# A change to a kernel

A Trainium2 kernel in raw Bass. Each change is traced through the code before it is run; then its result is given, and at the end why.

## The inputs

From the reference program:

~~~python
D_MODEL = 1024
BATCH = 1
SEQ = 256
DEPTH = 1
DEC_BATCH = 1
DEC_SEQ = 1024
PAST_LEN = 128
GLA_HEADS = 4
GLA_DK = D_MODEL // 8
GLA_DV = D_MODEL // 4
GLA_QK_W = GLA_HEADS * GLA_DK
GLA_V_W = GLA_HEADS * GLA_DV
GLA_RANK = 16
GLA_TAU = 16.0
GLA_CHUNK = 64
DILATED_GROUPS = ((128, 1), (512, 4), (2048, 16))
N_GROUPS = len(DILATED_GROUPS)
ATT_HEADS = 4
ATT_HD = 128
ATT_W = N_GROUPS * ATT_HEADS * ATT_HD
ATT_OUT_W = ATT_HEADS * ATT_HD
ATT_QBLOCK = 64
NEG_INF = -1e30
D_FF = 4 * D_MODEL
PLE_DIM = 256
RMS_EPS = 1e-6
IN_SIZES = (GLA_QK_W, GLA_QK_W, GLA_V_W, GLA_V_W, GLA_RANK, GLA_RANK,
            ATT_W, ATT_W, ATT_W, D_MODEL, D_MODEL)
D_IN = sum(IN_SIZES)
kernel_name = "hybrid_gla_dilated_attn_encoder"
_drawn_inputs = setup_inputs
def setup_inputs(seed: int = 0) -> dict:
    key = jax.random.key(seed)
    ks = jax.random.split(key, 24)
    f32 = jnp.float32
    def nrm(k, shape, scale):
        return jax.random.normal(k, shape, f32) * scale
    def gain(k, shape):
        return 1.0 + 0.05 * jax.random.normal(k, shape, f32)
    return {
        "x_prompt": nrm(ks[0], (BATCH, SEQ, D_MODEL), 1.0),
        "x_sample": nrm(ks[1], (DEC_BATCH, DEC_SEQ, D_MODEL), 1.0),
        "p_prompt": nrm(ks[2], (DEPTH, BATCH, SEQ, PLE_DIM), 1.0),
        "p_sample": nrm(ks[3], (DEPTH, DEC_BATCH, DEC_SEQ, PLE_DIM), 1.0),
        "norm_mix_g": gain(ks[4], (D_MODEL,)),
        "w_in": nrm(ks[5], (D_MODEL, D_IN), D_MODEL ** -0.5),
        "gla_wa2_f": nrm(ks[6], (GLA_RANK, GLA_QK_W), GLA_RANK ** -0.5),
        "gla_ba_f": nrm(ks[7], (GLA_QK_W,), 0.1),
        "gla_wa2_b": nrm(ks[8], (GLA_RANK, GLA_QK_W), GLA_RANK ** -0.5),
        "gla_ba_b": nrm(ks[9], (GLA_QK_W,), 0.1),
        "gla_norm_g": gain(ks[10], (GLA_DV,)),
        "attn_qnorm_g": gain(ks[11], (N_GROUPS, ATT_HD)),
        "attn_knorm_g": gain(ks[12], (N_GROUPS, ATT_HD)),
        "w_branch_a": nrm(ks[13], (GLA_V_W, D_MODEL), GLA_V_W ** -0.5),
        "w_branch_b": nrm(ks[14], (ATT_OUT_W, D_MODEL), ATT_OUT_W ** -0.5),
        "w_out": nrm(ks[15], (D_MODEL, D_MODEL), D_MODEL ** -0.5),
        "norm_mlp_g": gain(ks[16], (D_MODEL,)),
        "w_mlp1": nrm(ks[17], (D_MODEL, D_FF), D_MODEL ** -0.5),
        "w_mlp2": nrm(ks[18], (D_FF, D_MODEL), D_FF ** -0.5),
        "norm_ple_g": gain(ks[19], (D_MODEL,)),
        "w_ple_gate": nrm(ks[20], (D_MODEL, D_MODEL), D_MODEL ** -0.5),
        "w_ple_proj": nrm(ks[21], (PLE_DIM, D_MODEL), PLE_DIM ** -0.5),
    }
def setup_inputs(seed=0):
    import zlib
    import numpy as np
    out = dict(_drawn_inputs(seed))
    spreads = {}
    factors = {'gla_ba_f': 5.698,
     'gla_ba_b': 5.756,
     'gla_norm_g': 3.433,
     'attn_qnorm_g': 8.0,
     'attn_knorm_g': 8.0,
     'norm_ple_g': 26.935}
    for name, (base, spread) in spreads.items():
        noise = np.random.default_rng([zlib.crc32(name.encode()), seed]).standard_normal(out[name].shape)
        drawn = base * np.exp(spread * noise) if base else spread * noise
        out[name] = __import__('jax').numpy.asarray(drawn.astype(out[name].dtype))
    for name, factor in factors.items():
        out[name] = (out[name] * factor).astype(out[name].dtype)
    return out
~~~

## The kernel

This version passes the check below. Parts that the changes do not touch are left out, as marked.

~~~python
from contextlib import ExitStack
import concourse.bass as bass
from concourse import mybir
ALU = mybir.AluOpType
ACT = mybir.ActivationFunctionType
F32 = mybir.dt.float32
FR = mybir.dt.float32r
U8 = mybir.dt.uint8
I32 = mybir.dt.int32
P = 128
MAP_BYTES = 212832
EPS = 1e-6
# ... lines 13 to 20 left out
        self.before, self.per, self.n = self.n, per, 0
# ... lines 22 to 25 left out
def encoder(nc, a, out_p, out_s):
# ... lines 27 to 80 left out
    with ExitStack() as ctx:
# ... lines 82 to 196 left out
        banks = ctx.enter_context(nc.psum_tensor("banks", [P, 8, 512], F32))
        bank = [banks[:, i, :] for i in range(8)]
# ... lines 199 to 237 left out
        evac = sem("evac")
# ... lines 239 to 242 left out
        x_sumsq, x_r, x_norm, x_tr, x_high, x_low = (
            sem("x_sumsq", 0), sem("x_r", 0), sem("x_norm", 0), sem("x_tr", 0), sem("x_high", 0), sem("x_low", 0))
# ... lines 245 to 258 left out
        lr_high = sem("lr_high", 0)
# ... lines 260 to 702 left out
        def _(pool):
# ... lines 704 to 733 left out
            def store_gate(n, zrow, rows, stored):
                pool.wait_ge(evac, slab_chunks(n + 1) + 1)
# ... lines 736 to 977 left out
            for t in range(KT):
# ... lines 979 to 986 left out
                if t < KT - 1:
                    pool.wait_ge(evac, slab_chunks(N_C2 + t + 1) + 1)
# ... lines 989 to 1077 left out
        def _(pe):
            def ready(n, c):
                if c == 0:
                    pe.wait_ge(w_split, n + 2)
                pe.wait_ge(evac, slab_chunks(n - 1) + c + 2)
# ... lines 1083 to 1234 left out
            def gla_steps(h, tick):
                t_lr = T_LR if h else T_LR_0
                if tick in t_lr:
                    d = t_lr.index(tick)
                    if d == 0:
                        pe.wait_ge(wa2_split, 2 * h + 3)
                        pe.wait_ge(gate_ready, 3 * h + 1)
                        if h == 0:
                            pe.wait_ge(evac, 4)
# ... lines 1244 to 1250 left out
                    if j == 0:
                        pe.wait_ge(prep_d, 6 * h + 7)
                    else:
                        pe.wait_ge(a_ready, 10 * h + j + 1)
                        pe.wait_ge(kdn_ready, 9 * h + j + 1)
                    fw, bw = slice(j * P, j * P + P), slice((NT - 1 - j) * P, (NT - j) * P)
                    for d in range(2):
                        mm = nc.tensor.matmul(bank[3][:, d * P:d * P + P], ar[:, K_ROW[d], fw], ar[:, Q_ROW[d], fw],
                                              start=True, stop=True, skip_group_check=True)
                    if j not in ENDS[0]:
                        mm = nc.tensor.transpose(bank[3][:, 2 * P:3 * P], ar[:, E_ROW[0], fw], ident[:])
                    if j not in ENDS[1]:
                        mm = nc.tensor.transpose(bank[3][:, 3 * P:4 * P], ar[:, E_ROW[1], bw], ident[:])
                    mm.then_inc(pre_done, 1)
                if tick == T_OUT + 11:
                    pe.wait_ge(osq_sum, h + 2)
                    pe.wait_ge(s_ready, STATES * h + STATES + 1)
                    for c, (t0, tw) in enumerate(CHUNKS):
                        nc.tensor.matmul(bank[3 + c][:, 0:tw], ones_r[:], oq_parts[:, t0:t0 + tw],
                                         start=True, stop=True).then_inc(oss_done, 1)
                if tick == T_GLA - 4:
                    prelude(0)
                j, at_ = divmod(tick - T_GLA, GSTEP)
                if not 0 <= j < NT:
                    return
                jb = NT - 1 - j
                if at_ == 1:
                    if j < NT - 1:
                        pe.wait_ge(kdn_ready, 9 * h + j + 2)
                    if j == 0:
                        pe.wait_ge(gv_loaded, 32 * h + 32)
                        pe.wait_ge(prt_read, 30 * h + 31)
                        pe.wait_ge(o_read, 30 * h + 31)
                        pe.wait_ge(y_read, 2 * h + 3)
                    else:
                        pe.wait_ge(s_ready, STATES * h + states_to(j) + 1)
                    for d, tile in ((0, j), (1, jb)):
                        if j not in ENDS[d]:
                            nc.tensor.matmul(bank[4 + d][:, 0:DV], kdn[:, j % 2, d, :], keyvals(tile),
                                             start=True, stop=True).then_inc(u_done, 1)
                    pe.wait_ge(a_ready, 10 * h + j + 2)
                    if 1 <= j <= 5:
                        pe.wait_ge(go_copied, outputs_to(5) * h + outputs_to(j) + 1)
                    elif j > 5:
                        pe.wait_ge(go_added, 10 * h + 2 * (j - 5) + 1)
                    for v in range(2):
                        mm = nc.tensor.matmul(bank[6][:, v * P:v * P + P], keyvals(j)[:, v * P:v * P + P],
                                              amat[:, j % 2, :], start=v == 0, stop=v == 1 and j in BEGINS[0],
                                              skip_group_check=True)
                    if j in BEGINS[0]:
                        mm.then_inc(o_done, 1)
                    for d, tile in ((0, j), (1, jb)):
                        if j not in BEGINS[d]:
                            for v in range(2):
                                mm = nc.tensor.matmul(bank[6 + d][:, v * P:v * P + P], state[:, d, j % 2, v * P:v * P + P],
                                                      ar[:, Q_ROW[d], tile * P:tile * P + P],
                                                      start=d == 1 and v == 0, stop=v == 1, skip_group_check=True)
                            mm.then_inc(o_done, 1)
                    if j + 1 < NT:
                        prelude(j + 1)
# ... lines 1311 to 1316 stand in the diff
                        pe.wait_ge(y_read, 3)
                    for s in range(steps_to(tick), steps_to(tick + 1)):
                        t, c, k = s // 24, s % 24 // 8, s % 8
                        if h == 0 and s < 8:
                            continue
                        if k == 0:
                            if c == 0:
                                pe.wait_ge(w_split, N_HEAD + t + 1 + h * SLOTS + 1)
                            pe.wait_ge(evac, slab_chunks(N_HEAD + t - 1) + c + 1 + h * (3 * SLOTS) + (0 if h == 0 and t == 0 else 1))
                        mm = steps(w_slot(N_HEAD + t + h * SLOTS), c, k, k + 1, KT, act_hi, act_lo)
                        if k == 7:
                            mm.then_inc(mm_done, 1)
                    for g in range(3):
                        unit_steps(h, g, tick - 24 * (3 + 3 * g))
                    gla_steps(h, tick)
            for j in range(REST):
                whole(N_REST + j, (N_REST + j) % 2, KT, act_hi, act_lo)
            with pe.Fori(0, KT) as j:
                n = N_C1 + 2 * j
                whole(n, N_C1 % 2, KT, act_hi, act_lo, lambda c: pe.wait_ge(c_low, 8 * c + 13))
                whole(n + 1, (N_C1 + 1) % 2, 4, ob_hi, ob_lo, lambda c: pe.wait_ge(c_low, 5))
            def column_sum(c, row):
                t0, tw = CHUNKS[c]
                return nc.tensor.matmul(bank[c][:, 0:tw], ones[:], row[:, t0:t0 + tw],
                                        start=True, stop=True, skip_group_check=True)
            def out_tile(i, e, last):
                n = N_C2 + e + 2 * i
                xt = x_row(e).rearrange("p (n d) -> p n d", d=P)
                def transposed_x_in():
                    pe.wait_ge(xn_loaded[e], VAL_STORED + 32 * i + 32)
                    pe.wait_ge(xt_read, 6 * i + 3 * e + 1)
                    for c, (t0, tw) in enumerate(CHUNKS):
                        for q in range(tw // P):
                            mm = nc.tensor.transpose(bank[3 + c][:, q * P:q * P + P], xt[:, t0 // P + q, :], ident[:])
                        mm.then_inc(xt_done, 1)
                if not last and e == 0:
                    transposed_x_in()
                for c, (t0, tw) in enumerate(CHUNKS):
                    if not last and e and c == 1:
                        transposed_x_in()
                    ready(n, c)
                    pe.wait_ge(m_low, (11, 19, 25)[c])
                    if last:
                        if c == 0:
                            pe.wait_ge(xn_loaded[e], VAL_STORED + 32 * i + 32)
                        for q in range(tw // P):
                            nc.tensor.matmul(bank[c][:, q * P:q * P + P], xt[:, t0 // P + q, :], ident[:],
                                             start=q == 0, stop=False, skip_group_check=True)
                    steps((N_C2 + e) % 2, c, 0, KT, KT, act_hi, act_lo, first=not last).then_inc(mm_done, 1)
            with pe.Fori(0, KT // 2 - 1) as i:
                for e in range(2):
                    out_tile(i, e, False)
            out_tile(KT // 2 - 1, 0, False)
            out_tile(KT // 2 - 1, 1, True)
            def s_product(g):
                i, q, m = product(g)
                if unsplit(g):
                    pe.wait_ge(sw_sum, sums_of(g) + 1)
                else:
                    pe.wait_ge(sw_low, splits(g) + 1)
                if g < 2:
                    pe.wait_ge(evac, slab_chunks(N_D - 1) + g + 3)
# ... lines 1379 to 1512 left out
        def _(act):
            A = nc.scalar.activation
            own = Chain()
            def split_high(n, slot, width=1024):
                act.wait_ge(w_loaded, 16 * n + 32)
                act.wait_ge(mm_done, slab_chunks(n - 1) + 1)
                A(w_hi[:, slot, 0:width], w_raw[:, 0:width], ACT.Copy).then_inc(w_high, 1)
            def chunk_done(n, c):
                act.wait_ge(mm_done, slab_chunks(n) + c + 2)
            lr = w_raw[:].rearrange("p (k n) -> p k n", n=P)
            act.dma_start(pr[0:KT, 0, 0:P], a["norm_mix_g"].rearrange("(k p) -> k p", p=P)).then_inc(g_mix_loaded, 16)
            act.dma_start(lr[:, :, 32:64], w_in[:, :, C_LR:C_LR + 2 * RANK]).then_inc(w_loaded, 32)
            done = []
            def squares(t, before):
                act.wait_ge(x_loaded[t], 16)
                if before:
                    act.wait_ge(x_sumsq, before)
                A(x_sq[:], x_in[:, t, :], ACT.Square, accum_out=ssx[:, t:t + 1]).then_inc(x_sumsq, 1)
            def x_highs(c, k0, k1):
                t0, tw = CHUNKS[c]
                for k in range(k0, k1):
                    q = c * KT + k
                    act.wait_ge(x_tr, x_turned(q))
                    A(act_hi[:, k, t0:t0 + tw], bank[3 + q % 5][:, 0:tw], ACT.Copy, scale=g_mix[:, k:k + 1]
                      ).then_inc(x_high, 1)
            def values_high(b, e):
                act.wait_ge(val_loaded[b % 2][e], (16, 32)[b % 2] * (b // 2 + 1))
                k = slice(HALF_K * e, HALF_K * e + HALF_K)
                A(val_hi[b % 2][:, k, :], val_raw[b % 2][:, k, :], ACT.Copy).then_inc(val_high, 1)
            def values_out(i):
                act.wait_ge(val_done, value_done(i))
                if i == 0:
                    act.wait_ge(x_sumsq, 7)
                    act.wait_ge(x_sumsq_d, 3)
                if i >= 5:
                    act.wait_ge(val_stored[i % 5], 16 * (i // 5))
                A(val_out[:, i % 5, :], bank[value_bank(i)][:], ACT.Copy).then_inc(val_evac, 1)
            for before, t in enumerate((0, 1, 2, 3)):
                squares(t, before)
            act.wait_ge(g_turned, 1)
            A(g_mix[:], bank[0][:, 0:KT], ACT.Copy).then_inc(g_turned, 1)
            act.wait_ge(g_turned, 2)
            values_high(0, 0)
            x_highs(0, 0, KT)
            values_high(0, 1)
            squares(4, 4)
            squares(6, 5)
            squares(8, 6)
            for i in range(3):
                values_out(i)
            x_highs(1, 0, 5)
            act.wait_ge(primed, 2)
            act.wait_ge(w_zero, 2)
            act.wait_ge(w_loaded, 32)
            A(w_hi[:, 0, :], w_raw[:], ACT.Copy).then_inc(w_high, 1)
            values_out(3)
            x_highs(1, 5, KT)
            values_out(4)
            x_highs(2, 0, 5)
            act.wait_ge(w_loaded, 48)
            A(w_hi[:, 1, :], w_raw[:], ACT.Copy).then_inc(w_high, 1)
            values_out(5)
# ... lines 1575 to 1580 stand in the diff
            for c, (t0, tw) in enumerate(CHUNKS):
                act.wait_ge(mm_done, (2, 4, 5)[c])
                if c == 0:
                    act.wait_ge(x_sumsq, 7)
                A(ar[0:32, 2, t0:t0 + tw], bank[1 + c][32:64, 0:tw], ACT.Copy).then_inc(lr_high, 1)
                act.wait_ge(x_norm, 8 + c + 1)
                for r0 in (0, 64):
                    A(lowrank[r0:r0 + 32, t0:t0 + tw], ar[0:32, 3, t0:t0 + tw], ACT.Copy).then_inc(lr_high, 1)
            act.wait_ge(evac, 4)
            act.wait_ge(const_dve, 2)
            def unit_steps(h, g, tau):
                u = 3 * h + g
                kz, qz = (z[:, 3 * (g % 2) + i, :] for i in range(2))
                t_sq, t_fold, t_cp, t_low, t_ss, t_r, t_norm = UNIT_TICKS if g else UNIT_TICKS_0 if h else UNIT_TICKS_FIRST
                if tau in t_sq:
                    e = t_sq.index(tau)
                    act.wait_ge(evac, slab_chunks(N_HEAD + 2 * g + 1 + e) + h * (3 * SLOTS) + 1)
                    if g == 0 and e == 0:
                        act.wait_ge(const_pool, 2)
                        act.wait_ge(head_done, h + 1)
                    act.wait_ge(sq_low, max(2 * u + e, 1))
                    if e == 1 and g == 0:
                        act.wait_ge(oa_stored, 32 * h + 16)
                        if h == 0:
                            for stored in val_stored:
                                act.wait_ge(stored, VAL_STORED)
                    A(ar[:, SQ_ROW[e], :], (kz, qz)[e], ACT.Square).then_inc(sq_made, 1)
                if tau in t_cp:
                    e = t_cp.index(tau)
                    act.wait_ge(sq_folded, 4 * u + 2 * e + 3)
                    act.wait_ge(ss_done, 3 * u + 1)
                    A(sq_parts[64 * e:64 * e + 32, 0, :], ar[0:32, SQ_ROW[e], :], ACT.Copy).then_inc(sq_ready, 1)
                for c, (t0, tw) in enumerate(CHUNKS):
                    if tau != t_r[c]:
                        continue
                    act.wait_ge(ss_done, 3 * u + c + 2)
                    if c == 0:
                        act.wait_ge(qk_ready, 2 * u + 1)
                    A(ar[:, 1, t0:t0 + tw], bank[(3, 4, 7)[c]][:, 0:tw], ACT.Ln, bias=eps[:], scale=1.0 / P).then_inc(ln_done, 1)
                    if c == 2:
                        act.wait_ge(ln_done, 3 * u + 4)
                        A(ar[:, 1, :], ar[:, 1, :], ACT.Exp, scale=-0.5).then_inc(r_ready, 1)
                b, at_ = divmod(tau - T_BLOCK - 2, BSTEP)
                if at_ == 0 and 0 <= b < BLK:
                    act.wait_ge(max_done, 10 * u + b + 2)
                    c0, c1 = key_columns(g, b)
                    A(pr[:, b % 2, c0:c1], pr[:, b % 2, c0:c1], ACT.Exp, bias=st[:, b:b + 1], scale=-1.0,
                      accum_out=st[:, BLK + b:BLK + b + 1]).then_inc(exp_done, 1)
                b, at_ = divmod(tau - T_BLOCK - 2 - BSTEP, BSTEP)
                if at_ == 0 and 0 <= b < BLK:
                    act.wait_ge(prt_done, 10 * u + b + 2)
                    if b >= 2:
                        act.wait_ge(pv_done, 10 * u + b)
                    w_ = P * len(pieces(g, b))
                    A(prt[:, b % 2, 0:w_], bank[5][:, 0:w_], ACT.Copy).then_inc(prt_read, 1)
            def gla_steps(h, tick):
                t_y, t_exp, t_ln = (T_Y, T_EXP, T_LN) if h else (T_Y_0, T_EXP_0, T_LN_0)
                if (h == 0 and tick == T_WA2_0) or (h + 1 < H and tick == T_WA2):
                    n = h if tick == T_WA2_0 else h + 1
                    act.wait_ge(head_loaded, 64 * (n + 1))
# ... lines 1641 to 1689 left out
                if tick == T_OUT + 12:
                    act.wait_ge(oss_done, 3 * h + 4)
                    for c, (t0, tw) in enumerate(CHUNKS):
                        A(ar[:, 10, t0:t0 + tw], bank[3 + c][:, 0:tw], ACT.Ln, bias=eps[:], scale=1.0 / DV).then_inc(act_own, 1)
                        act.wait_ge(act_own, own.value())
                    A(ar[:, 10, :], ar[:, 10, :], ACT.Exp, scale=-0.5).then_inc(gate_ready, 1)
                if tick == T_GLA - 3:
                    decayed(0)
                j, at_ = divmod(tick - T_GLA, GSTEP)
                if 0 <= j < NT and at_ == 3 and j + 2 < NT:
                    decayed(j + 1)
                j, at_ = divmod(tick - T_GLA - 3, GSTEP)
                if 0 <= j < 5 and at_ == 0:
                    if j == 0:
                        act.wait_ge(prep_d, 6 * h + 7)
                        act.wait_ge(ob_stored, 16 * h + 16)
                        act.wait_ge(gate_stored, 48 * h + 32)
                    for d, tile in ((0, j), (1, NT - 1 - j)):
                        if d and j in BEGINS[1]:
                            continue
                        act.wait_ge(o_done, OUTPUTS * h + output_at(d, j) + 2)
                        A(o_gla[:, :, tile * P:tile * P + P], bank[6 + d][:, 0:DV].rearrange("p (v t) -> p v t", v=2),
                          ACT.Copy).then_inc(go_copied, 1)
            def row_free(h, t):
                if t == 0:
                    act.wait_ge(o_done, OUTPUTS * h + 1)
                elif t == 1:
                    act.wait_ge(head_done, h + 1)
                    if h == 0:
                        act.wait_ge(prep_d, 3)
                elif t < 4:
                    act.wait_ge(gate_stored, 48 * h + 16)
                    if h == 0:
                        act.wait_ge(prep_d, t + 2)
                elif t < 6:
                    act.wait_ge(scores_done, 30 * h + 11)
                elif t < 8:
                    act.wait_ge(scores_done, 30 * h + 21)
                elif t == 8:
                    act.wait_ge(sq_low, 6 * h + 7)
                elif t == 9:
                    act.wait_ge(pv_done, 30 * h + 31)
                elif t == 10:
                    act.wait_ge(ob_ready, h + 2)
                elif t == 11:
                    act.wait_ge(gate_stored, 48 * h + 48)
                else:
                    act.wait_ge(prep_d, 6 * h + 7)
            for h in range(H):
                for tick in range(TICKS + 1):
                    if tick in EVACUATED:
                        t, c = EVACUATED[tick]
                        if c == 0:
                            row_free(h, t)
                        t0, tw = CHUNKS[c]
                        chunk_done(N_HEAD + t + h * SLOTS, c)
                        dst, src = work[:, Z_OF[t], t0:t0 + tw], bank[c][:, 0:tw]
                        if 2 <= t < 6:
                            dst = by_residue(work[:, Z_OF[t], :], t // 2, c)
                            src = src.rearrange("p (l r) -> p r l", r=dst.shape[1])
# ... lines 1750 to 1757 stand in the diff
                            if i % NT in (2, 3) and i < (VBLOCKS - 1) * NT:
                                values_high(i // NT + 1, i % NT - 2)
                            unit_steps(0, 0, STAGE + i)
                            gla_steps(0, STAGE + i)
                    if tick in SPLIT:
                        n = N_HEAD + SPLIT[tick] + 1 + h * SLOTS
                        split_high(n, w_slot(n))
                    for g in range(3):
                        unit_steps(h, g, tick - 24 * (3 + 3 * g))
                    gla_steps(h, tick)
            for j in range(REST):
                split_high(N_REST + j + 1, (N_REST + j + 1) % 2)
                if j == 0:
                    act.wait_ge(head_done, H + 1)
                for c, (t0, tw) in enumerate(CHUNKS):
                    chunk_done(N_REST + j, c)
                    if j == 2 and c == 0:
                        act.wait_ge(row_stored[j - 2], 16)
                    A(REST_ROWS[j][:, t0:t0 + tw], bank[c][:, 0:tw], ACT.Copy).then_inc(evac, 1)
                    if j == REST - 1:
                        if c == 0:
                            act.wait_ge(oa_loaded, 16 * KT)
                        for k in range(KT):
                            A(act_hi[:, k, t0:t0 + tw], merged[:, k, t0:t0 + tw], ACT.Copy).then_inc(c_high, 1)
                if j == REST - 2:
                    act.wait_ge(ob_loaded, 64)
                    for k in range(4):
                        A(ob_hi[:, k, :], work[:, 4 + k, :], ACT.Copy).then_inc(c_high, 1)
            def merged_high(c, k):
                t0, tw = CHUNKS[c]
                act.wait_ge(m_done, 3 * k + c + 2)
                A(act_hi[:, k, t0:t0 + tw], merged[:, k, t0:t0 + tw], ACT.Copy).then_inc(m_high, 1)
            def gates_sigmoid(j):
                for e in range(2):
                    act.wait_ge(g_loaded, VAL_STORED + 32 * j + 32)
                    A(work[:, 16 + e, :], work[:, 16 + e, :], ACT.Sigmoid).then_inc(g_sig, 1)
            with act.Fori(0, KT - 1) as j:
                n = N_C1 + 2 * j
                split_high(n + 1, (N_C1 + 1) % 2, 512)
                gates_sigmoid(j)
                split_high(n + 2, N_C1 % 2)
            split_high(N_C2 - 1, (N_C2 - 1) % 2, 512)
            chunk_done(N_C2 - 2, 0)
            for k in range(KT - 1):
                merged_high(0, k)
            gates_sigmoid(KT - 1)
            chunk_done(N_C2 - 2, 1)
            for k in range(3):
                merged_high(1, k)
            split_high(N_C2, N_C2 % 2)
            for k in range(3, KT - 1):
                merged_high(1, k)
            merged_high(0, KT - 1)
            chunk_done(N_C2 - 2, 2)
            for k in range(KT - 1):
                merged_high(2, k)
            merged_high(1, KT - 1)
            merged_high(2, KT - 1)
            act.wait_ge(m_low, 3 * KT + 1)
            def piece_high(m, a):
# ... lines 1818 to 1841 left out
            def out_tile(t):
# ... lines 1843 to 1847 left out
                act.wait_ge(evac, slab_chunks(n + 1) + 1)
# ... lines 1849 to 1867 left out
            for c, (t0, tw) in enumerate(CHUNKS):
                act.wait_ge(mm_done, slab_chunks(N_D - 1) + c + 2)
                A(work[:, KT - 1, t0:t0 + tw], bank[c][:, 0:tw], ACT.Copy).then_inc(evac, 1)
                act.wait_ge(evac, slab_chunks(N_D - 1) + c + 2)
# ... lines 1872 to 2083 left out
                    y_out(i, c)
            for c in range(1, 3):
                y_out(KT - 1, c)
                act.wait_ge(yt_read, 3 * (KT - 1) + c + 1)
                store_chunk(nc.scalar, KT - 1, c)
        @block.vector
        def _(dve):
            v_ = nc.vector
            own = Chain()
            def split_low(n, slot, width=1024):
                dve.wait_ge(w_high, n + 2)
                v_.tensor_tensor(w_lo[:, slot, 0:width], w_raw[:, 0:width], w_hi[:, slot, 0:width].bitcast(F32),
                                 ALU.subtract).then_inc(w_split, 1)
            def chunk_done(n, c):
                dve.wait_ge(mm_done, slab_chunks(n) + c + 2)
            lr = w_raw[:].rearrange("p (k n) -> p k n", n=P)
            v_.memset(lr[:, :, 0:32], 0.0).then_inc(w_zero, 1)
            v_.memset(lr[:, :, 64:P], 0.0).then_inc(w_zero, 1)
            def squares(t, before):
                dve.wait_ge(x_loaded[t], 16)
                if before:
                    dve.wait_ge(x_sumsq_d, before)
                v_.tensor_tensor_reduce(out=x_sq2[:], in0=x_in[:, t, :], in1=x_in[:, t, :], scale=1.0, scalar=0.0,
                                        op0=ALU.mult, op1=ALU.add, accum_out=ssx[:, t:t + 1]).then_inc(x_sumsq_d, 1)
            def normed_x(g):
                dve.wait_ge(x_r, g + 1)
                for t in (2 * g, 2 * g + 1):
                    v_.tensor_scalar(x_in[:, t, :], x_in[:, t, :], rx[:, t:t + 1], None, ALU.mult).then_inc(x_norm, 1)
            def x_lows(c, k0, k1):
                t0, tw = CHUNKS[c]
                for k in range(k0, k1):
                    q = c * KT + k
                    dve.wait_ge(x_high, x_part(q))
                    v_.scalar_tensor_tensor(out=act_lo[:, k, t0:t0 + tw], in0=bank[3 + q % 5][:, 0:tw],
                                            scalar=g_mix[:, k:k + 1], in1=act_hi[:, k, t0:t0 + tw].bitcast(F32),
                                            op0=ALU.mult, op1=ALU.subtract).then_inc(x_low, 1)
            def values_low(b, e):
                dve.wait_ge(val_high, value_part(2 * b + e))
                k = slice(HALF_K * e, HALF_K * e + HALF_K)
                v_.tensor_tensor(val_lo[b % 2][:, k, :], val_raw[b % 2][:, k, :], val_hi[b % 2][:, k, :].bitcast(F32),
                                 ALU.subtract).then_inc(val_low, 1)
            normed_x(0)
            normed_x(1)
            values_low(0, 0)
            x_lows(0, 0, 4)
            x_lows(0, 4, KT)
            values_low(0, 1)
            squares(5, 0)
            squares(7, 1)
            normed_x(2)
            normed_x(3)
            squares(9, 2)
            x_lows(1, 0, 5)
            dve.wait_ge(primed, 2)
            lr_w = w_hi[:, 0, :].rearrange("p (k n) -> p k n", n=P)
            dve.wait_ge(w_high, 2)
            v_.tensor_tensor(lr_w[:, :, 64:96], lr[:, :, 32:64], lr_w[:, :, 32:64].bitcast(F32), ALU.subtract
                             ).then_inc(w_split, 1)
            x_lows(1, 5, KT)
# ... lines 2143 to 2148 stand in the diff
            dve.wait_ge(dve_own, own.value())
            dve.wait_ge(const_dma, 80)
            v_.tensor_scalar(g_k[:], g_k[:], -(P ** -0.5), None, ALU.mult).then_inc(const_dve, 1)
            for c, (t0, tw) in enumerate(CHUNKS):
                dve.wait_ge(lr_high, 3 * c + 1)
                if c == 0:
                    dve.wait_ge(x_sumsq_d, 3)
                v_.tensor_tensor(ar[0:32, 3, t0:t0 + tw], bank[1 + c][0:32, 0:tw], ar[0:32, 2, t0:t0 + tw], ALU.add
                                 ).then_inc(x_norm, 1)
                dve.wait_ge(lr_high, 3 * c + 3)
                v_.tensor_tensor(lowrank[32:64, t0:t0 + tw], ar[0:32, 3, t0:t0 + tw], lowrank[0:32, t0:t0 + tw].bitcast(F32),
                                 ALU.subtract).then_inc(evac, 1)
            def unit_steps(h, g, tau):
                u = 3 * h + g
                kz, qz = (z[:, 3 * (g % 2) + i, :] for i in range(2))
                t_sq, t_fold, t_cp, t_low, t_ss, t_r, t_norm = UNIT_TICKS if g else UNIT_TICKS_0 if h else UNIT_TICKS_FIRST
                for i in range(4):
                    if tau != t_fold[i]:
                        continue
                    e = i // 2
                    if i % 2 == 0:
                        dve.wait_ge(sq_made, 2 * u + e + 2)
                        v_.tensor_tensor(ar[0:64, SQ_ROW[e], :], ar[0:64, SQ_ROW[e], :], ar[64:P, SQ_ROW[e], :], ALU.add).then_inc(sq_folded, 1)
                        dve.wait_ge(sq_folded, 4 * u + 2 * e + 2)
                        continue
                    v_.tensor_tensor(ar[0:32, SQ_ROW[e], :], ar[0:32, SQ_ROW[e], :], ar[32:64, SQ_ROW[e], :], ALU.add).then_inc(sq_folded, 1)
                    dve.wait_ge(sq_folded, 4 * u + 2 * e + 3)
                if tau in t_low:
                    e = t_low.index(tau)
                    dve.wait_ge(sq_ready, 2 * u + e + 2)
                    v_.tensor_tensor(sq_parts[64 * e + 32:64 * e + 64, 0, :], ar[0:32, SQ_ROW[e], :],
                                     sq_parts[64 * e:64 * e + 32, 0, :].bitcast(F32), ALU.subtract).then_inc(sq_low, 1)
                if tau == T_BIAS:
                    if g == 0:
                        dve.wait_ge(const_pool, 2)
                        v_.tensor_copy(slope[:], slopes[:, 3 * h:3 * h + 3]).then_inc(dve_own, 1)
                        dve.wait_ge(dve_own, own.value())
                    dve.wait_ge(max_done, 10 * u + 1)
                    v_.tensor_scalar(bias_w[:], dist_w[:], slope[:, g:g + 1], None, ALU.mult).then_inc(dve_own, 1)
                    dve.wait_ge(dve_own, own.value())
                    if g:
                        v_.tensor_scalar(bias_b[:], dist_2[:], slope[:, g:g + 1], None, ALU.mult).then_inc(dve_own, 1)
                        dve.wait_ge(dve_own, own.value())
                b, at_ = divmod(tau - T_BLOCK - 1, BSTEP)
                if at_ == 0 and 0 <= b < BLK:
                    if g == 2 and b == 8:
                        dve.wait_ge(max_done, 10 * u + b + 1)
                        v_.tensor_scalar(bias_b[:], dist_8[:], slope[:, g:g + 1], None, ALU.mult).then_inc(dve_own, 1)
                        dve.wait_ge(dve_own, own.value())
                    dve.wait_ge(scores_done, 10 * u + b + 2)
                    if b == 0:
                        dve.wait_ge(stt_done, 2 * h + g + 1)
                        dve.wait_ge(prt_done, 10 * u + 1)
                    if b >= 2:
                        dve.wait_ge(prt_done, 10 * u + b)
                    c0, c1 = key_columns(g, b)
                    bias = bias_b[:] if window(g, b) is None else bias_w[:, c0:c1]
                    if c1 - c0 == 192:
                        outside = slice(0, 64) if c0 else slice(192, 256)
# ... lines 2208 to 2337 left out
                    v_.tensor_tensor(ar[0:64, 10, :], ar[0:64, 10, :], ar[64:P, 10, :], ALU.add).then_inc(dve_own, 1)
                    dve.wait_ge(dve_own, own.value())
                    dve.wait_ge(o_done, OUTPUTS * h + OUTPUTS + 1)
                    v_.tensor_copy(oq_parts[0:64, :], ar[0:64, 10, :]).then_inc(dve_own, 1)
                    dve.wait_ge(dve_own, own.value())
                    v_.tensor_tensor(oq_parts[64:P, :], ar[0:64, 10, :], oq_parts[0:64, :].bitcast(F32), ALU.subtract
                                     ).then_inc(osq_sum, 1)
                if tick == T_OUT + 6:
                    for v in range(2):
                        dve.wait_ge(gate_ready, 3 * h + v + 2)
                        v_.tensor_tensor(ar[:, v, :], ar[:, v, :], z[:, 1 + v, :], ALU.mult).then_inc(dve_own, 1)
                        dve.wait_ge(dve_own, own.value())
                        v_.scalar_tensor_tensor(out=ar[:, v, :], in0=o_gla[:, v, :], scalar=g_gla[:, v:v + 1],
                                                in1=ar[:, v, :], op0=ALU.mult, op1=ALU.mult).then_inc(dve_own, 1)
                        dve.wait_ge(dve_own, own.value())
                if tick == T_OUT + 15:
                    dve.wait_ge(gate_ready, 3 * h + 4)
                    v_.tensor_tensor(o_gla[:, 0, :], ar[:, 0, :], ar[:, 10, :], ALU.mult).then_inc(dve_own, 1)
                    dve.wait_ge(dve_own, own.value())
                    v_.tensor_tensor(o_gla[:, 1, :], ar[:, 1, :], ar[:, 10, :], ALU.mult).then_inc(head_done, 1)
                if tick == T_GLA - 2:
                    masked(0)
                j, at_ = divmod(tick - T_GLA, GSTEP)
                if 0 <= j < NT:
                    if at_ == 1:
                        for d in range(2):
                            if j in ENDS[d]:
                                continue
                            dve.wait_ge(u_done, STATES * h + state_at(d, j) + 2)
                            if j:
                                dve.wait_ge(o_done, OUTPUTS * h + outputs_to(j) + 1)
                                dve.wait_ge(s_ready, STATES * h + states_to(j) + 1)
                            tile = j if d == 0 else NT - 1 - j
                            after, before = state[:, d, 1 - j % 2, :], state[:, d, j % 2, :]
                            if j in BEGINS[d]:
                                ins = v_.tensor_copy(after, bank[4 + d][:, 0:DV])
                            else:
                                ins = v_.scalar_tensor_tensor(out=after, in0=before, scalar=ebt[:, d, tile:tile + 1],
                                                              in1=bank[4 + d][:, 0:DV], op0=ALU.mult, op1=ALU.add)
                            ins.then_inc(s_ready, 1)
                    if at_ == 4 and j + 1 < NT:
                        masked(j + 1)
                j, at_ = divmod(tick - T_GLA - 3, GSTEP)
                if 5 <= j < NT and at_ == 0:
                    for d, tile in ((0, j), (1, NT - 1 - j)):
                        dve.wait_ge(o_done, OUTPUTS * h + output_at(d, j) + 2)
                        if j == 5:
                            dve.wait_ge(go_copied, outputs_to(5) * (h + 1) + 1)
                        o = o_gla[:, :, tile * P:tile * P + P]
                        src = bank[6 + d][:, 0:DV].rearrange("p (v t) -> p v t", v=2)
                        if d == 0 and NT - 1 - j in BEGINS[1]:
                            v_.tensor_copy(o, src).then_inc(go_added, 1)
                        else:
                            v_.tensor_tensor(o, src, o, ALU.add).then_inc(go_added, 1)
            for h in range(H):
                dve.wait_ge(head_done, h + 1)
                for p0 in (0, 64):
                    v_.tensor_copy(halves_r[p0:p0 + 64, p0:p0 + 64], ones[p0:p0 + 64, p0:p0 + 64]).then_inc(dve_own, 1)
                    v_.tensor_scalar(halves_r[p0:p0 + 64, 64 - p0:P - p0], ones[p0:p0 + 64, 0:64], 0.0, None, ALU.mult
                                     ).then_inc(dve_own, 1)
# ... lines 2398 to 2405 stand in the diff
                                values_low(b, e)
                        for i in range(NT, VBLOCKS * NT):
                            unit_steps(0, 0, STAGE + i)
                            gla_steps(0, STAGE + i)
                    if tick - 1 in SPLIT:
                        n = N_HEAD + SPLIT[tick - 1] + 1 + h * SLOTS
                        split_low(n, w_slot(n))
                    for g in range(3):
                        unit_steps(h, g, tick - 24 * (3 + 3 * g))
                    gla_steps(h, tick)
            for j in range(REST):
                split_low(N_REST + j + 1, (N_REST + j + 1) % 2)
                if j == REST - 2:
                    for k in range(4):
                        dve.wait_ge(c_high, k + 2)
                        v_.tensor_tensor(ob_lo[:, k, :], work[:, 4 + k, :], ob_hi[:, k, :].bitcast(F32), ALU.subtract
                                         ).then_inc(c_low, 1)
            q = 4
            for c, (t0, tw) in enumerate(CHUNKS):
                for k in range(KT):
                    q += 1
                    dve.wait_ge(c_high, q + 1)
                    v_.tensor_tensor(act_lo[:, k, t0:t0 + tw], merged[:, k, t0:t0 + tw],
                                     act_hi[:, k, t0:t0 + tw].bitcast(F32), ALU.subtract).then_inc(c_low, 1)
            M_HIGH = ([(0, k) for k in range(KT - 1)] + [(1, k) for k in range(KT - 1)] + [(0, KT - 1)]
                      + [(2, k) for k in range(KT - 1)] + [(1, KT - 1), (2, KT - 1)])
            def merged_low(c, k):
                t0, tw = CHUNKS[c]
                dve.wait_ge(m_high, M_HIGH.index((c, k)) + 2)
                v_.tensor_tensor(act_lo[:, k, t0:t0 + tw], merged[:, k, t0:t0 + tw],
                                 act_hi[:, k, t0:t0 + tw].bitcast(F32), ALU.subtract).then_inc(m_low, 1)
            def gated_product(j, e, c):
                n = N_C1 + 2 * j
                t0, tw = CHUNKS[c]
                gate = work[:, 16 + e, t0:t0 + tw]
                chunk_done(n + e, c)
                v_.tensor_tensor(gate, bank[c][:, 0:tw], gate, ALU.mult).then_inc(evac, 1)
                if e == 1:
                    dve.wait_ge(evac, slab_chunks(n + 1) + c + 2)
                    both = merged[:, bass.ds(j, 1), t0:t0 + tw].rearrange("p o t -> p (o t)")
                    v_.tensor_tensor(both, work[:, 16, t0:t0 + tw], gate, ALU.add).then_inc(m_done, 1)
            def merge_tile(j, last):
                n = N_C1 + 2 * j
                split_low(n + 1, (N_C1 + 1) % 2, 512)
                if last:
                    for k in range(KT - 1):
                        merged_low(0, k)
                dve.wait_ge(g_sig, 2 * j + 2)
                for c in range(3):
                    gated_product(j, 0, c)
                split_low(n + 2, N_C1 % 2)
                dve.wait_ge(g_sig, 2 * j + 3)
                for c in range(3):
                    gated_product(j, 1, c)
                    if last and c < 2:
                        for k in range(2):
                            merged_low(c + 1, k)
                        merged_low(c, KT - 1)
                        for k in range(2, KT - 1):
# ... lines 2465 to 2502 left out
            def squares_added(t):
# ... lines 2504 to 2506 left out
                for c, (t0, tw) in enumerate(CHUNKS):
                    dve.wait_ge(xt_read, 3 * t + c + 2)
                    dve.wait_ge(mm_done, slab_chunks(n) + c + 2)
                    v_.tensor_tensor(row[:, t0:t0 + tw], bank[c][:, 0:tw], row[:, t0:t0 + tw], ALU.add).then_inc(evac, 1)
# ... lines 2511 to 2873 left out
~~~

## The check

Each version is built for the chip and then run in the instruction-level simulator with its race detector on. The run must end, and the outputs must be finite and agree with the reference within bounds. A version can fail by a data race, a semaphore race, a deadlock, NaN or inf, wrong values, a read of memory that it has not written, or a refusal by the build. The simulator fills memory that was never written with NaN and refuses most reads of bytes that still belong to an earlier tile.

## Change 1, to the kernel above

~~~diff
--- before.py
+++ after.py
@@ -1311,6 +1311,7 @@
             for h in range(H):
                 for tick in range(TICKS):
                     if h == 0 and tick == 24:
+                        pe.wait_ge(evac, 4)
                         for i in range(NT, VBLOCKS * NT):
                             gla_steps(0, STAGE + i)
                             values_tile(i)
@@ -1575,6 +1576,8 @@
             x_highs(2, 5, KT)
             for i in range(6, NT):
                 values_out(i)
+                if i < 8:
+                    values_high(1, i - 6)
             for stored in val_stored:
                 act.wait_ge(stored, 32)
             act.wait_ge(const_dma, 80)
@@ -1750,8 +1753,6 @@
                         A(dst, src, ACT.Copy, scale=DK ** -0.5 if t == 6 else 1.0).then_inc(evac, 1)
                     if tick == TICKS:
                         break
-                    if h == 0 and tick in (9, 17):
-                        values_high(1, int(tick == 17))
                     if h == 0 and tick == 24:
                         for i in range(NT, VBLOCKS * NT):
                             values_out(i)
@@ -2143,6 +2144,8 @@
             x_lows(2, 0, 5)
             split_low(1, 1)
             x_lows(2, 5, KT)
+            values_low(1, 0)
+            values_low(1, 1)
             v_.memset(bias_b[:], 1.0).then_inc(dve_own, 1)
             dve.wait_ge(dve_own, own.value())
             v_.tensor_copy(ones_r[:], bias_b[:]).then_inc(dve_own, 1)
@@ -2398,8 +2401,6 @@
                     own.value()
                     dve.wait_ge(dve_own, own.value())
                 for tick in range(TICKS):
-                    if h == 0 and tick in (9, 17):
-                        values_low(1, int(tick == 17))
                     if h == 0 and tick == 24:
                         for b in range(2, VBLOCKS):
                             for e in range(2):
~~~

### Trace

1. Hunks in order.
 - PE, h = 0, tick 24: adds `pe.wait_ge(evac, 4)` before the value tiles.
 - ACT prologue: `values_high(1, i - 6)` after `values_out(6)` and `values_out(7)`. It touches val_raw[1], val_hi[1], val_loaded[1] and val_high.
 - ACT tick loop: the same two calls leave ticks 9 and 17.
 - DVE prologue: `values_low(1, 0)` and `values_low(1, 1)` after `x_lows(2, 5, KT)`. They touch val_raw[1], val_hi[1], val_lo[1], val_high and val_low.
 - DVE tick loop: the same two calls leave ticks 9 and 17.

2. Call arguments. i runs 6, 7, 8, 9, and `i < 8` gives e = 0 and e = 1. Each half is converted exactly once, as before. Shapes, dtypes and engines are unchanged, and no allocation is added.

3. Could the increment order on val_high or val_low shift? ACT issues (0,0), (0,1), (1,0), (1,1), and the later `values_high(i // NT + 1, i % NT - 2)` gives block 2 from i = 12. DVE issues (0,0), (0,1), (1,0), (1,1), then `range(2, VBLOCKS)`. Both sequences match the former ones, so `value_part(2 * b + e)` keeps its meaning.

4. Is there a cycle between ACT and DVE? DVE `values_low(1, 1)` needs ACT past `values_out(7)`, which needs val_done and val_stored[2] at 16. All 24 x_lows and both early weight splits stand ahead of it on DVE, so that input work is not held back. ACT's prologue up to `values_high(1, 1)` asks DVE only for `x_sumsq_d` 3 and w_zero, both issued earlier. ACT asks for const_pool and x_norm only afterwards. DVE's lowrank work comes later on both queues. No cycle appears in the printed lines.

5. Can val_loaded[1] reach 32 this early? `values_high(1, e)` waits for 32 * (0 + 1) = 32. The load and its guards are left out, so a guard needing tick-loop progress cannot be checked. No printed line shows such a guard.

6. Does the early write of val_hi[1] or val_lo[1] hit live input data? Before it, ACT has waited `x_tr` for every q through 23, so the transposes reading x_in are complete. DVE follows through x_high and val_high. ACT squares are covered by `x_sumsq` 7 and DVE squares by `x_sumsq_d` 3, both in `values_out(0)`. The address map is left out. An overlap with ar rows 2 and 3, written just after the prologue, cannot be excluded, but nothing printed places these buffers there.

7. Which order did the removed blocks give PE? DVE's `values_low(1, ...)` formerly stood after the three lowrank subtractions, so a PE wait on val_low for block 1 also covered bank[1 + c], c = 0..2. Now val_low can arrive before banks 1 to 3 are read. In the PE tick loop, t = 0, c = 1 waits evac for slab_chunks(N_HEAD - 1) + 2, and c = 2 waits for one more. With the lowrank slab as the first, these are 2 and 3, covering banks 1 and 2. Bank 3 needs 4.

8. The new `pe.wait_ge(evac, 4)` supplies it. evac begins at 1, as ACT's own `act.wait_ge(evac, 4)` after three chunks agrees. Its third lowrank increment follows `lr_high` 3 * 2 + 3 = 9, so ACT's bank 3 read and lowrank copies are complete too, as are the DVE x_lows from banks 3 to 7, since ACT reached that point only after their prologue uses and DVE's own dve_own wait follows them.

9. The x_low increments are x_lows' completion signals. PE's prologue value tiles are in omitted lines, so their x_low waits cannot be quoted. Those tiles read act_lo in the same prologue, which the change does not alter.

10. Can evac 4 hang PE or be met by other increments? The three increments need lowrank products, which PE issued before the loop, and ACT's copies, which wait for mm_done 2, 4, 5. ACT's slab copies begin only after its own evac 4 wait, so no other producer can fill the count. `gla_steps` repeats the same wait.

11. Other uses of the lost order: ones_r is ordered by `dve.wait_ge(dve_own, own.value())` before lowrank work, and halves_r by the same kind of wait before later sq_low signals. The chain counter is not consumed by values_low. Reuse of val_hi[0] by block 2 still follows `values_out(12)`, after all of block 0. An earlier val_low may release a block 3 load into val_raw[1]. Its subtraction has then completed, and the ACT read precedes it through val_high.

12. Weighing: the riskiest new access is PE's write at tick 24 to a bank still read by the lowrank evacuation, closed by the new evac wait. The hidden load guard (a hang) and the hidden address map (a race) remain as residual risks. Neither follows from printed code, so a pass is forecast.

Verdict before the run: it passes the check (chance of passing: 72 in 100).

### Result

The version passed the check. It also gave the right result on a Trainium2 chip.

## Why change 1 passed

A near version failed with a data race:

~~~text
PsumBankConflict: PSUM bank conflict (core 0): PE WRITE(banks) and the earlier DVE READ(banks) both use PSUM bank 3, partitions 0-31, and nothing orders them: the earlier instruction is DVE instruction #54 and engine PE is only synchronized with DVE instructions through #53.
Prior Instruction I-21270 : DVE TensorTensor wait:S[lr_high]>=7 out=[dt.float32@work_54_set+12544:[[23040, 32], [1, 256]]] in=[dt.float32@banks_set+1536:[[4096, 32], [1, 256]], dt.float32@work_54_set+11264:[[23040, 32], [1, 256]]] op=AluOpType.add  update:S[x_norm]++1
[cut]
~~~

From that version to this one:

~~~diff
--- before.py
+++ after.py
@@ -1312,4 +1312,5 @@
                 for tick in range(TICKS):
                     if h == 0 and tick == 24:
+                        pe.wait_ge(evac, 4)
                         for i in range(NT, VBLOCKS * NT):
                             gla_steps(0, STAGE + i)
~~~

The easiest place to break is PE's value work at tick 24. DVE reads bank 3 in the c = 2 add, `bank[1 + c][0:32, 0:tw]`.

In the kernel before the change, `values_low(1, ...)` stood on DVE after all three lowrank subtractions, so a PE wait on `val_low` for block 1 (its line is left out) likely covered that read. The change moves these calls ahead of the lowrank work.

The near version lacks only `pe.wait_ge(evac, 4)`. Its message names DVE #54, waiting `lr_high` >= 7 = 3 * 2 + 1, which is that add, and says PE is synchronized only through #53. By the printed order that is the c = 1 subtraction, the second of the three, whose increment takes `evac` from 2 to 3 (it begins at 1). The PE instruction is not named; it is likely the value tile's matmul.

The new wait needs the third subtraction, which follows the add through `lr_high` 9 and also follows ACT's bank 3 read. It cannot hang in the printed lines: nothing in those three increments depends on tick 24. The rule is in the message and in the Trainium skill's page "PSUM — Partial Sum Buffer": two engines on one bank and quadrant must be ordered.

The trace in hindsight. The forecast was right. Step 7 decided it: `evac` 3 covers banks 1 and 2, and bank 3 needs 4, which the near version's "through #53" confirms.

Steps 5, 6 and 9 rest on left-out load guards, the address map and PE's prologue waits; steps 7 and 11 also assume unseen `val_low` waits. The clean check settles the doubts about a load guard hang and an overlap for this program. The chip run separately shows a right result there, though one run does not prove every ordering.

To carry over. When a subtraction that signals a semaphore moves ahead of other work on its engine, list what waits on that semaphore had also ordered, above all PSUM bank reads, and check that another wait now covers the last of them.
